# A change to a kernel

A Trainium2 kernel in Tile. Each change is traced through the code before it is run; then its result is given, and at the end why.

## The inputs

From the reference program:

~~~python
D_MODEL = 1024
BATCH = 1
SEQ = 2048
DEPTH = 1
CHUNK = 64
D_MIX = D_MODEL
EPS = 1e-6
NEG = -1e30
ATT_HEAD_DIM = 64
D_ATT = D_MIX // 4
ATT_HEADS = D_ATT // ATT_HEAD_DIM
ATT_LEFT_CHUNKS = 8
ATT_BAND = (ATT_LEFT_CHUNKS + 1) * CHUNK
MAX_REL = 128
N_REL = 2 * MAX_REL + 1
D_ML = D_MIX // 2
ML_HEADS = 4
ML_HEAD_DIM = D_ML // ML_HEADS
ML_CONV = 4
D_CONV = D_MIX - D_ATT - D_ML
CONV_WIDTH = 31
IN_SIZES = (D_ATT, D_ATT, D_ATT, D_ATT,
            D_ML, D_ML, D_ML, D_ML, D_ML,
            ML_HEADS, ML_HEADS,
            D_CONV, D_CONV, D_CONV)
D_IN = 4 * D_ATT + 5 * D_ML + 2 * ML_HEADS + 3 * D_CONV
kernel_name = "hybrid_chunk_attn_mlstm_conformer_conv"
_first_inputs = setup_inputs
_narrow_inputs = setup_inputs
~~~

The reference program's inputs, by name, type and shape:

~~~text
x: float32 [1, 2048, 1024]
norm_g: float32 [1, 1024]
w_in: float32 [1, 1024, 4360]
att_q_g: float32 [1, 64]
att_k_g: float32 [1, 64]
att_rel_bias: float32 [1, 4, 257]
ml_qk_conv_w: float32 [1, 4, 1024]
ml_qk_conv_b: float32 [1, 1024]
ml_b_i: float32 [1, 4]
ml_b_f: float32 [1, 4]
ml_out_g: float32 [1, 512]
cv_dw_w: float32 [1, 31, 256]
cv_dw_b: float32 [1, 256]
cv_ln_g: float32 [1, 256]
cv_ln_b: float32 [1, 256]
w_out: float32 [1, 1024, 1024]
~~~

## The kernel

This version passes the check below. Parts that the changes do not touch are left out, as marked.

~~~python
import collections
from contextlib import ExitStack
import concourse.bass as bass
import concourse.tile as tile
from concourse import mybir
from concourse.masks import make_identity
from concourse._compat import with_exitstack
F32 = mybir.dt.float32
F32R = mybir.dt.float32r
AF = mybir.ActivationFunctionType
ALU = mybir.AluOpType
AX = mybir.AxisListType
P = 128
S = 2048
D = 1024
TQ = 512
NQ = S // TQ
NB = TQ // P
KT = D // P
CS = 0.25 * 128.0 ** -0.5
# ... lines 21 to 31 stand in the diff
PLAN = ([("kv", TM, 8)] + [(f"c{a}{j}", CM, 2) for j in range(2) for a in "ba"]
# ... lines 33 to 42 stand in the diff
for _n, _k, _c in PLAN:
    PIECES[_n] = list(range(_at, _at + _c))
    _at += _c
NPIECE = _at
GATED = set(PIECES["qg"])
def order_of(q):
    return [f"out{i}" for i in range(8)] if q == NQ else (LATER if q else FIRST) + TAIL
LOG = None
@with_exitstack
def kernel_body(ctx: ExitStack, tc: tile.TileContext, x, xT, wp, wq, norm_g, qg, kg, bias, far,
                       mcw, mcb, gb, ml_g, cvw, cvb, ln_g, ln_b, out):
    nc = tc.nc
    PE, V, A, G = nc.tensor, nc.vector, nc.scalar, nc.gpsimd
    free = {"V": 0.0, "A": 0.0, "G": 0.0, "D": 0.0}
    wrote, read, grain = {}, {}, {}
    class Pool:
        def __init__(self, name, bufs, space=None):
            self.bufs, self.rings = bufs, {}
            self.pool = ctx.enter_context(tc.tile_pool(name=name, bufs=bufs, **({"space": space} if space else {})))
        def old(self, tag, bufs=None):
            ring = self.rings.get(tag, [])
            bufs = bufs or self.bufs
            return max([v for k, v in ends[ring[-bufs]].items()] + [0.0]) if len(ring) >= bufs else 0.0
        def tile(self, shape, dt, name, tag, bufs=None, cut=None, **k):
            t = self.pool.tile(shape, dt, name=name, tag=tag, **({"bufs": bufs} if bufs else {}), **k)
            n = t.tensor.name
            ends[n] = {"old": self.old(tag, bufs)}
            wrote[n, -1] = ends[n]["old"]
            if cut:
                grain[n] = cut
            self.rings.setdefault(tag, []).append(n)
            return t
    ends = collections.defaultdict(dict)
    const = Pool("const", 1)
    wpool = Pool("wpool", 2)
    dram = Pool("dram", 1, bass.MemoryType.DRAM)
    xpool = Pool("xpool", 2)
    io = Pool("io", 2)
    sl = Pool("sl", 2)
    sm = Pool("sm", 3)
    ps_mm = Pool("ps_mm", 2, bass.MemoryType.PSUM)
    ps_s = Pool("ps_s", 1, bass.MemoryType.PSUM)
    ps_t = Pool("ps_t", 2, bass.MemoryType.PSUM)
    ps_o = Pool("ps_o", 1, bass.MemoryType.PSUM)
    def ctile(shape, name, dt=F32):
# ... lines 88 to 102 stand in the diff
    mhalf = ctile([P, 16], "mhalf")
    G.memset(mhalf, -0.5)
    gx = ctile([P, KT], "gx")
# ... lines 106 to 120 left out
        dma(out=gqk, in_=qg.partition_broadcast(P))
        dma(out=kg_t, in_=kg.partition_broadcast(P))
        V.scalar_tensor_tensor(out=gqk, in0=gqk, scalar=0.125, in1=kg_t, op0=ALU.mult, op1=ALU.mult)
        dma(out=cvw_t, in_=cvw)
        V.tensor_scalar_mul(cvw_t, cvw_t, 0.5)
        dma(out=cvb_t, in_=cvb)
        dma(out=bias_t, in_=bias.rearrange("h p k -> p h k"))
        dma(out=far_t, in_=far.partition_broadcast(P))
        G.memset(bias_t[0:64, :, 192:256], NEG)
        dma(out=gb_t, in_=gb.partition_broadcast(P))
        dma(out=mcw_t, in_=mcw)
        dma(out=mcb_t, in_=mcb)
        dma(out=mlg, in_=ml_g)
        V.tensor_scalar_mul(mlg, mlg, 0.5)
        dma(out=lng, in_=ln_g)
        dma(out=lnb, in_=ln_b)
# ... lines 137 to 154 left out
    clk = {"t": 0.0, "tap": 0.0}
# ... lines 156 to 163 left out
        at = ap.offset % pitch
# ... lines 165 to 168 left out
    def busy(*aps):
        return max([max(read.get(k, 0.0), wrote.get(k, 0.0)) for ap in aps for k in keys(ap)]
                   + [wrote.get((ap.tensor.name, -1), 0.0) for ap in aps] + [0.0])
# ... lines 172 to 186 left out
    class Engine:
        def __init__(self, eng, key):
            self.eng, self.key = eng, key
        def __getattr__(self, name):
            fn = getattr(self.eng, name)
            def call(*a, **k):
                i = fn(*a, **k)
                aps = [v for v in a if isap(v)]
                out_ = [k["out"]] if "out" in k else aps[:1]
                aps = aps if "out" in k else aps[1:]
                acc = [k["accum_out"]] if isap(k.get("accum_out")) else []
# ... lines 198 to 217 left out
    V, A, G = Engine(V, "V"), Engine(A, "A"), Engine(G, "G")
    def dma(out, in_):
        start = max(clk["t"], rdy(in_), busy(out), free["D"])
        free["D"] = start + 4 * size(out) * out.shape[0] / 330e3
        was_read(in_, free["D"] + 1.0)
        was_written(out, free["D"] + 2.2)
        nc.sync.dma_start(out=out, in_=in_)
# ... lines 225 to 236 left out
    def mm(out_, lhsT, rhs, start, stop, share=1.0):
# ... lines 238 to 244 left out
    def spawn(gen, wait=0.0):
        c = {"g": gen, "r": clk["t"] + wait, "done": False}
        chains.append(c)
        return c
    def step(c):
        try:
            d = next(c["g"])
            c["r"] = clk["t"] + d if isinstance(d, (int, float)) else rdy(*d)
        except StopIteration:
            c["done"] = True
            chains.remove(c)
    def pace():
        while taps and free["V"] <= clk["t"] and clk["t"] - clk["tap"] >= TAP:
            clk["tap"] = clk["t"]
            fn, i = taps.pop(0)
            fn(i)
    def tick():
        for c in list(chains):
            if not c["done"] and c["r"] <= clk["t"]:
                step(c)
# ... lines 265 to 270 stand in the diff
                    if not c["done"]:
                        step(c)
                pace()
            else:
                t = min([c["r"] for c in chains] + ([until] if until is not None else []))
                if taps and free["V"] < t:
                    t = min(t, max(free["V"], clk["tap"] + TAP) + 0.01)
                stall(max(t, clk["t"] + 0.01), what)
                pace()
    def need(*aps, what=""):
        t = max([rdy(*aps)] + [wrote.get((ap.tensor.name, -1), 0.0) for ap in aps])
        if t > clk["t"]:
            wait_for(lambda: clk["t"] >= t, what or aps[0].tensor.name, t)
# ... lines 284 to 299 left out
    seq = [i for q, u in order for i in PIECES[u]]
# ... lines 301 to 303 left out
    st = {"raw": 0, "next": 0, "used": 0, "at": 0, "lag": 0}
    raws = {}
    late = []
    box = {}
    def cols(i):
        return 528 if i in GATED else 512
    ring = []
    def ring_free():
        return len(ring) < WB or ring[-WB]()
    def new_w(i, j):
        flat = wpool.tile([P, 1056], F32R, name=f"w_{i}", tag="w", bufs=WB)
# ... lines 315 to 331 stand in the diff
    def feeder():
        while st["next"] < len(seq):
            j = st["next"]
            i = seq[j]
            raw_fetch()
            while late and rdy(late[0][1]) <= clk["t"]:
                keep(*late.pop(0))
            if not ring_free():
                yield 0.1
            elif not fresh[j]:
# ... lines 342 to 345 left out
                dma(out=f(w), in_=f(kept[i]))
                ready[j] = w
                st["next"] += 1
            elif j not in raws or rdy(raws[j]) > clk["t"] or free["A"] > clk["t"] + 1.0:
                yield 0.1
            else:
                w = new_w(i, j)
                raw = raws.pop(j)
# ... lines 354 to 359 stand in the diff
    def spent(n=1):
        for _ in range(n):
            ready.pop(st["used"])
            st["used"] += 1
    def next_unit(name):
        q, u = order[st["at"]]
        assert u == name, (u, name)
        st["at"] += 1
        return u
    def piece(j):
        wait_for(lambda: j in ready, "piece")
        need(ready[j])
# ... lines 372 to 378 stand in the diff
        ps = ps_mm.tile([P, 512], F32, name=f"pmm_{u}", tag="mm")
# ... lines 380 to 387 stand in the diff
        n = 264 if gated else 512
        step_ = 2 if gated else 1
        j0 = st["used"]
        ps = ps_new(u)
        c = slice(b * P, (b + 1) * P)
        i = 0
        for k in range(KT):
            w = piece((st["used"] if b == NB - 1 else j0 + k // step_))
            w = w[:, :, (k % step_) * n:(k % step_ + 1) * n] if gated else w
            need(xt[:, :, k, c])
            for s_, m_ in PASS:
                mm(ps[:, 0:n], xt[:, s_, k, c], w[:, m_, :], i == 0, i == 3 * KT - 1)
# ... lines 400 to 404 left out
    def cm(xt, u, ks=None):
        next_unit(u)
        ps = ps_new(u)
        i = 0
        for k in range(KT):
            w = piece(st["used"]).rearrange("p a (k c) -> p a k c", k=4)
            if ks is not None:
                wait_for(lambda: k in ks, f"{u} k{k}")
            need(xt[:, :, k, :])
            for s_, m_ in PASS:
                mm(ps, w[:, s_, k % 4, :], xt[:, m_, k, :], i == 0, i == 3 * KT - 1)
                i += 1
                tick()
            if k % 4 == 3:
                spent()
        return ps
    def split_to(mt, k, src):
        A.copy(out=mt[:, 0, k, :], in_=src)
        yield (mt[:, 0, k, :],)
        V.tensor_tensor(out=mt[:, 1, k, :], in0=src, in1=f(mt[:, 0, k, :]), op=ALU.subtract)
    done = set()
    def x_first(xt):
        rs = sm.tile([P, NB], F32, name="xrs", tag="xrs", bufs=2)
        ss = sm.tile([P, 2 * NB], F32, name="xss", tag="xss", bufs=1)
        xs = [io.tile([P, D], F32, name="xs", tag="io", padded_shape=[P, 1056]) for _ in range(2)]
        big = io.tile([P, 2, D], F32, name="xbig", tag="og", bufs=1, cut=D)
        xs += [big[:, i, :] for i in range(2)]
        for b in range(NB):
# ... lines 433 to 439 stand in the diff
            t = xs[b]
            yield (t,)
# ... lines 442 to 454 stand in the diff
            for hk in range(2):
                yield from bank_wait()
                pt, pt_ = bank("pxt")
# ... lines 458 to 473 stand in the diff
            yield max(0.0, busy(big) - clk["t"])
            for i in range(2):
                dma(out=big[:, i, :], in_=x[q * TQ + (b + i) * P:q * TQ + (b + i + 1) * P, :])
            for i in range(2):
                t = big[:, i, :]
                while rdy(t) > clk["t"] or ps_s.old("s") > clk["t"]:
                    yield max(0.05, max(rdy(t), ps_s.old("s")) - clk["t"])
                dump = ps_s.tile([P, D], F32, name="pdump", tag="s")
                A.activation(out=dump, in_=t, func=AF.Square, accum_out=ss[:, b + i:b + i + 1])
        yield (ss,)
# ... lines 484 to 490 stand in the diff
        yield from bank_wait()
# ... lines 492 to 506 stand in the diff
                t = xk[k - 2]
                yield (t, rb)
                yield max(0.0, busy(xt[:, 0, k - 2, :]) - clk["t"])
# ... lines 510 to 544 stand in the diff
    def do_kv(q, xt):
        next_unit("kv")
        cs = []
        for b in range(NB):
# ... lines 549 to 583 stand in the diff
        pend = []
        items = []
        qc = None
        att = [spawn(scores(q, items, pend)), spawn(attend(q, pend, ao))]
# ... lines 588 to 593 stand in the diff
        qb = q * NB + b
        n = min(qb + 1, 5)
# ... lines 596 to 604 left out
        pss = ps_s.tile([P, 1024], F32, name="pss", tag="s")
        o_ = off
        for (c_, w_) in pieces:
# ... lines 608 to 614 stand in the diff
        if n == 5:
            V.memset(pss[64:128, off:off + 64], NEG)
        if lo:
            nf = sm.tile([P, 1], F32, name="nf", tag="nf")
            V.tensor_tensor_reduce(out=pr[:, 0:lo], in0=pss[:, off:off + lo],
# ... lines 620 to 622 left out
        V.tensor_tensor_reduce(out=pr[:, lo:nk], in0=pss[:, off + lo:off + nk],
                               in1=bias_t[:, h, 256 - nk + lo:256],
                               scale=-1.0, scalar=first, op0=ALU.add, op1=ALU.min, accum_out=nm)
        return pr, nm, n, qb
    def scores(q, items, pend):
        for i in range(4 * NB):
            while not items or len(pend) >= DEPTH:
# ... lines 630 to 639 stand in the diff
            spawn(soft(entry, pr[:, 0:n * P], nm, li))
    def soft(entry, pr, nm, li):
        yield (nm, pr)
        A.activation(out=pr, in_=pr, func=AF.Exp, scale=-1.0, bias=nm, accum_out=li)
        yield (li, pr)
        V.reciprocal(out=li, in_=li)
        V.tensor_scalar(out=pr, in0=pr, scalar1=li, scalar2=None, op0=ALU.mult)
        entry["ok"] = True
    def attend(q, pend, ao):
        pair = []
        for i in range(4 * NB):
            while not pend or not pend[0]["ok"]:
                yield 0.15
            e = pend[0]
            pr, n, qb, b_, h_ = e["pr"], e["n"], e["qb"], e["b"], e["h"]
# ... lines 655 to 661 stand in the diff
                yield from bank_wait()
                pt, pt_ = bank("ptp")
                for t in range(a0, a1):
                    tp(pt[:, t - a0, :], pr[:, t * P:(t + 1) * P])
                if eng is A:
                    A.copy(out=pT[:, a0:a1, :], in_=pt[:, 0:a1 - a0, :])
                else:
# ... lines 669 to 674 stand in the diff
                for t in range(n):
                    for hh in range(2):
# ... lines 677 to 682 stand in the diff
    def do_v(q, xt, vt):
        next_unit("v")
        for b in range(NB):
            ps = tm(xt, "v", b)
            A.copy(out=vt[:, :, b, 0:128], in_=ps.rearrange("p (h c) -> p h c", h=4))
            ps_done(ps)
    def gates(q, gt, FR, dd, cols, dec):
        fr = gt[:, 4:8, :].rearrange("p h b -> p (h b)")
# ... lines 691 to 696 stand in the diff
        yield (z,)
        V.tensor_scalar(out=z2, in0=z, scalar1=2.0, scalar2=None, op0=ALU.add)
        V.reciprocal(out=z2, in_=z2)
        V.tensor_tensor(out=z, in0=z, in1=z2, op=ALU.mult)
        V.tensor_tensor(out=z2, in0=z, in1=z, op=ALU.mult)
        V.tensor_scalar(out=pp, in0=z2, scalar1=1.0 / 17, scalar2=None, op0=ALU.mult)
        for j in (15, 13, 11, 9, 7, 5, 3):
            V.scalar_tensor_tensor(out=pp, in0=pp, scalar=1.0 / j, in1=z2, op0=ALU.add, op1=ALU.mult)
        V.scalar_tensor_tensor(out=pp, in0=pp, scalar=1.0, in1=z, op0=ALU.add, op1=ALU.mult)
        V.tensor_scalar(out=z, in0=fr, scalar1=0.0, scalar2=None, op0=ALU.min)
# ... lines 707 to 717 stand in the diff
        V.tensor_tensor_scan(out=rb, data0=rf, data1=zrow, initial=0.0, op0=ALU.add, op1=ALU.add)
        V.tensor_tensor(out=rc, in0=rc, in1=rb, op=ALU.subtract)
        V.tensor_tensor_scan(out=rcm, data0=rc, data1=rc, initial=NEG, op0=ALU.max, op1=ALU.max)
        yield (rcm, rb)
        yield from bank_wait()
        pt, pt_ = bank("ptr")
        tp(pt[0:1, 0, 0:NR], rcm[:, 127:128], NR)
        tp(pt[0:1, 0, NR:2 * NR], rb[:, 127:128], NR)
        row = sm.tile([1, 5, NR], F32, name="row", tag="row", bufs=1)
        V.tensor_copy(out=row[:, 0:2, :], in_=pt[0:1, 0, 0:2 * NR].rearrange("p (a b) -> p a b", a=2))
# ... lines 728 to 735 left out
        V.tensor_copy(out=m0.rearrange("p (h b) -> p h b", h=4), in_=mst[:, :, 0:NB])
        nx = row[:, 4, :]
        V.tensor_tensor(out=nx, in0=row[:, 0, :], in1=m0, op=ALU.max)
        V.tensor_scalar(out=nx, in0=nx, scalar1=-1.0, scalar2=None, op0=ALU.mult)
        dr = row[:, 2, :]
        V.tensor_tensor(out=dr, in0=m0, in1=nx, op=ALU.add)
        A.activation(out=dr, in_=dr, func=AF.Exp)
        yield (row,)
        dma(out=dd, in_=dr)
        dma(out=dec, in_=dd[0, :].partition_broadcast(P))
        yield from bank_wait()
        pt, pt_ = bank("ptc")
        tp(pt[0:NR, 0, 0:1], m0, 1)
        tp(pt[0:NR, 0, 1:2], nx, 1)
# ... lines 750 to 756 stand in the diff
        A.activation(out=rf, in_=rc, func=AF.Exp, bias=col[:, 1:2])
        yield (R2,)
        dma(out=FR, in_=R2)
        V.tensor_tensor(out=rb, in0=R2[:, 0, :], in1=rb, op=ALU.subtract)
        A.activation(out=rb, in_=rb, func=AF.Exp)
        yield (R,)
        yield from bank_wait()
        pt, pt_ = bank("ptw")
        for i, r in enumerate((rc, rf, rb)):
# ... lines 766 to 771 stand in the diff
    def do_o(q, xt):
        next_unit("o")
        og = io.tile([P, NB, 512], F32, name="og", tag="og", bufs=1, cut=P)
        for b in range(NB):
            ps = tm(xt, "o", b)
            A.activation(out=og[:, b, :], in_=ps, func=AF.Tanh, scale=0.5)
            ps_done(ps)
# ... lines 779 to 788 stand in the diff
        for j in range(3):
            V.scalar_tensor_tensor(out=acc, in0=raw[:, j:j + 512], scalar=mcw_t[:, i, j:j + 1], in1=acc,
                                   op0=ALU.mult, op1=ALU.add)
        G.tensor_copy(out=mch[:, i, :], in_=raw[:, 512:515])
        yield (acc,)
# ... lines 794 to 806 stand in the diff
        yield (dt, cols)
        for b in range(NB):
            V.scalar_tensor_tensor(out=dt[:, b, :], in0=dt[:, b, :], scalar=cols[:, 0, h, b:b + 1],
# ... lines 810 to 816 stand in the diff
        yield (k2,)
        yield from bank_wait()
        pk, pk_ = bank("pk")
        for b in range(NB):
            tp(pk[:, b, :], k2[:, b * P:(b + 1) * P])
        V.tensor_tensor(out=kw, in0=pk, in1=cols[:, 1, h, :].unsqueeze(2).to_broadcast([P, NB, P]),
                        op=ALU.mult)
        shut(pk_)
        while "q2" not in hb or "og" not in box:
            yield 0.5
        q2 = hb["q2"]
        og = box["og"]
        yield (q2, dt, iw)
        yield from bank_wait()
        pS, pS_ = bank("pS")
        for b in range(NB):
            c = slice(b * P, (b + 1) * P)
            mm(pS[:, b, :], k2[:, c], q2[:, c], True, True)
        V.scalar_tensor_tensor(out=dt, in0=pS, scalar=CS, in1=dt, op0=ALU.mult, op1=ALU.mult)
# ... lines 836 to 842 stand in the diff
            c = slice(b * P, (b + 1) * P)
            vv = vt[:, h, b, :]
            yield (dt, iw, kw, cst[h])
            while ps_o.old("o") > clk["t"] or rdy(dt, iw, kw, cst[h]) > clk["t"]:
                yield max(0.05, max(ps_o.old("o"), rdy(dt, iw, kw, cst[h])) - clk["t"])
            pp = ps_o.tile([P, 2, 256], F32, name="pp", tag="o")
            pu, ph = pp[:, 0, :], pp[:, 1, :]
            mm(pu[:, 0:129], kw[:, b, :], vv, True, True)
            mm(ph[:, 0:129], dt[:, b, :], vv, True, False)
            mm(ph[:, 0:129], iw[:, c], cst[h], False, True)
            V.scalar_tensor_tensor(out=cst[h], in0=cst[h], scalar=dec[:, h * NB + b:h * NB + b + 1],
                                   in1=pu[:, 0:129], op0=ALU.mult, op1=ALU.add)
            rd = sm.tile([P, 1], F32, name="rd", tag="rd")
            em = cols[:, 2, h, b:b + 1]
            V.tensor_scalar(out=rd, in0=ph[:, 128:129], scalar1=-1.0, scalar2=em, op0=ALU.mult, op1=ALU.max)
            V.scalar_tensor_tensor(out=rd, in0=ph[:, 128:129], scalar=em, in1=rd, op0=ALU.max, op1=ALU.max)
            V.reciprocal(out=rd, in_=rd)
            hm = og[:, b, hs]
# ... lines 861 to 867 stand in the diff
        yield (rs,)
        for b in range(NB):
            A.activation(out=og[:, b, hs], in_=og[:, b, hs], func=AF.Copy, scale=rs[:, b:b + 1])
        hb["want"] = True
        while ("z", h) not in box:
            yield 0.3
        yield (og[:, :, hs],)
        yield from bank_wait()
        pt, pt_ = bank("pto")
        for b in range(NB):
            tp(pt[:, b, :], og[:, b, hs])
        gz = box.pop(("z", h))
        V.scalar_tensor_tensor(out=gz, in0=pt.rearrange("p a b -> p (a b)"), scalar=mlg[:, h:h + 1], in1=gz,
                               op0=ALU.mult, op1=ALU.mult)
        shut(pt_)
# ... lines 883 to 904 stand in the diff
        ua = io.tile([P, 1056], F32, name="cvu", tag="io", cut=544)
        u = ua[:, 0:544]
        acc = ua[:, 544:1056]
# ... lines 908 to 913 stand in the diff
            A.activation(out=acc, in_=u[:, CW - 1:CW + 511], func=AF.Identity, scale=cvw_t[:, j, CW - 1:CW],
                         bias=cvb_t[:, j:j + 1])
            yield (acc,)
            taps.extend([(tap, i) for i in range(CW - 1)])
            box["taps", j] = True
        def tap(i):
            V.scalar_tensor_tensor(out=acc, in0=u[:, i:i + 512], scalar=cvw_t[:, j, i:i + 1], in1=acc,
                                   op0=ALU.mult, op1=ALU.add)
        spawn(first())
        return acc, u
    def ln_chain(convs, mt):
        while taps or not box.get(("taps", 1)) or not box.get(("taps", 0)):
# ... lines 926 to 931 left out
        for b in range(NB):
            yield from bank_wait()
# ... lines 934 to 942 left out
            rs = sm.tile([P, 1], F32, name="brs", tag="brs")
# ... lines 944 to 948 left out
        for j in range(2):
            while ("cz", j) not in box:
                yield 0.3
            yield (y[0], y[1])
            yield from bank_wait()
# ... lines 954 to 958 left out
            A.activation(out=t, in_=pt, func=AF.Tanh, scale=lng[:, j:j + 1], bias=lnb[:, j:j + 1])
            A.activation(out=u, in_=pt, func=AF.Identity, scale=lng[:, j:j + 1], bias=lnb[:, j:j + 1])
# ... lines 961 to 972 stand in the diff
        ps_done(ps)
        box[key] = t
    def att_gate(g, ps, ao):
# ... lines 976 to 1000 stand in the diff
    init_state()
    xks = None
    lnc = None
    for q in range(NQ):
        convs, heads, att, kdeps, gc = [], [], [], [], None
# ... lines 1006 to 1012 stand in the diff
                kdeps = do_kv(q, xt)
            elif u[:2] == "cb":
                if lnc:
                    wait_for(lambda: lnc["done"])
                convs.append(do_conv(q, xt, int(u[2]), xks))
            elif u == "qg":
                gt = sm.tile([P, 8, NB], F32, name="gt", tag="gt", bufs=1)
                ao = io.tile([P, 2, TQ], F32, name="ao", tag="ao", bufs=1)
                att = do_qg(q, xt, gt, ao, kdeps)
                cols_ = sm.tile([P, 3, 4, NB], F32, name="cols", tag="cols", bufs=2)
                dec = sm.tile([P, 4 * NB], F32, name="dec", tag="dec", bufs=2)
                FR = dram.tile([4 * NB, 2, P], F32, name="fr", tag="fr", bufs=2)
                dd = dram.tile([1, 4 * NB], F32, name="dd", tag="dd", bufs=2)
                gc = spawn(gates(q, gt, FR, dd, cols_, dec))
            elif u == "v":
                vt = io.tile([P, 4, NB, 129], F32, name="vt", tag="vt", bufs=1)
                G.memset(vt.rearrange("p h b c -> p (h b) c")[:, :, 128:129], 1.0)
                do_v(q, xt, vt)
            elif u == "o":
# ... lines 1032 to 1037 stand in the diff
                if h == 0:
                    box["mT"] = (xtile(f"mT_{q}"), q, set())
                heads.append(do_head(q, xt, h, vt, gc, cols_, dec, FR, heads[-1] if heads else None))
                if h == 3:
                    lnc = spawn(ln_chain(convs, box["mT"]))
            elif u[0] == "z":
                hb = heads[int(u[1])]
                wait_for(lambda: "want" in hb, u)
                step(spawn(gate(cm(xt, u), "gz", ("z", int(u[1])))))
            elif u[:2] == "cz":
                step(spawn(gate(cm(xt, u), "cz", (u[:2], int(u[2])))))
            elif u[:2] == "az":
# ... lines 1050 to 1062 stand in the diff
def _columns():
    import numpy as np
    o = np.cumsum([0, 256, 256, 256, 256, 512, 512, 512, 512, 512, 4, 4, 256, 256, 256])
    aq, ak, av, az, mq, mk, mv, mo, mz, mi, mf, ca, cb, cz = (int(v) for v in o[:14])
    r = np.arange
    c = {"kv": r(ak, ak + 512), "qg": np.concatenate([r(aq, aq + 256), r(mi, mi + 8)]), "v": r(mv, mv + 512),
         "o": r(mo, mo + 512)}
    for h in range(4):
        for n, b in (("mk", mk), ("mq", mq), ("z", mz)):
            c[f"{n}{h}"] = r(b + P * h, b + P * h + P)
    for j in range(2):
        for n, b in (("cb", cb), ("ca", ca), ("cz", cz), ("az", az)):
            c[f"{n}{j}"] = r(b + P * j, b + P * j + P)
    return c
def kernel(**inputs):
# ... lines 1078 to 1087 left out
    wp = np.zeros((NPIECE, P, 512), np.float32)
    for n, kind, _ in PLAN:
        w = w_out[:, :, P * int(n[3:]):P * int(n[3:]) + P] if n.startswith("out") else w_in[:, :, sel[n]]
        if n == "qg":
            wq = w.reshape(4, 2, P, 264).transpose(0, 2, 1, 3).reshape(4, P, 528)
# ... lines 1093 to 1118 left out
    for name, a in arrays.items():
        a = np.ascontiguousarray(a)
        feed[f"in_{name}"] = a
        args.append(nc.dram_tensor(f"in_{name}", a.shape, _mybir.dt.from_np(a.dtype),
                                   kind="ExternalInput").ap())
    args.append(nc.dram_tensor("out_0", (D, S), F32, kind="ExternalOutput").ap())
# ... lines 1125 to 1128 left out
~~~

## The check

Each version is built for the chip and then run in the instruction-level simulator with its race detector on. The run must end, and the outputs must be finite and agree with the reference within bounds. A version can fail by a data race, a semaphore race, a deadlock, NaN or inf, wrong values, a read of memory that it has not written, or a refusal by the build. The simulator fills memory that was never written with NaN and refuses most reads of bytes that still belong to an earlier tile. Tile gives a tile its slot at its first write; tiles of one tag take their slots in the order in which the code first writes them, while other ready work may be reordered; a deadlock over slots is found when the kernel is built. The race detector takes semaphore waits and drains, with what follows from them, as order. Queue order serves between TensorE's matmuls and transposes, except in the row-tile case below; on another engine it does not order a compute instruction's write after an earlier compute instruction's read, whatever the distance. It also counts as data races, when nothing orders them, two engines on one PSUM bank and 32-partition quadrant, reads included; two matmuls from different row tiles of one tiling mode into one bank and quadrant; and two Pool instructions in which different Q7 cores both read or both write the same 16 partitions, the cores being counted from each operand's start partition. A wait on an engine's compute instruction covers its earlier compute instructions. Most reads of SBUF or PSUM bytes last written under another tensor's name are refused, padding included.

## Change 1, to the kernel above

~~~diff
--- before.py
+++ after.py
@@ -21,11 +21,11 @@
 EPS = 1e-6
 NEG = -1e30
 CW = 31
-WB = 12
-LAG = 5
-XB, HB, AB, MB = 5, 4, 2, 1
-PTB, QSB, PRB = 2, 1, 3
+WB = 10
+LAG = 4
 DEPTH = 3
+SLOTS = {"X": (5, 512), "W": (4, 528), "H": (5, 512), "A": (2, 512), "M": (1, 516), "Q": (1, 768), "B": (2, 256), "R": (3, 640),
+         "T": (2, 640)}
 TAP = 1.2
 SEM = 0.12
 TM, CM = "tm", "cm"
@@ -33,10 +33,10 @@
         + [("qg", TM, 4), ("v", TM, 8), ("o", TM, 8)]
         + [(f"{n}{h}", CM, 2) for n in ("mk", "mq", "z") for h in range(4)]
         + [(f"{n}{j}", CM, 2) for n in ("az", "cz") for j in range(2)] + [(f"out{i}", CM, 2) for i in range(8)])
-FIRST = ["kv", "cb0", "ca0", "cb1", "ca1", "qg", "v", "o"]
-LATER = ["out0", "out1", "out2", "cb0", "ca0", "out3", "kv", "out4", "cb1", "ca1", "qg", "out5", "v", "out6", "o",
-         "out7"]
-TAIL = ["mk0", "mq0", "mk1", "mq1", "z0", "mk2", "mq2", "z1", "mk3", "mq3", "z2", "az0", "az1", "z3", "cz0", "cz1"]
+FIRST = ["kv", "cb0", "ca0", "cb1", "ca1", "qg", "v", "mk0", "mq0", "o", "mk1", "mq1"]
+LATER = ["out0", "out1", "out2", "cb0", "ca0", "out3", "kv", "out4", "cb1", "ca1", "qg", "out5", "v", "mk0", "mq0", "o",
+         "out6", "mk1", "mq1", "out7"]
+TAIL = ["z0", "mk2", "mq2", "z1", "mk3", "mq3", "az0", "az1", "z2", "cz0", "cz1", "z3"]
 KIND = {n: k for n, k, _ in PLAN}
 PIECES = {}
 _at = 0
@@ -88,15 +88,35 @@
         return const.tile(shape, dt, name=name, tag=name)
     def f(ap):
         return ap.bitcast(F32)
-    def slot(name, n, dt=F32, tag="H"):
-        return sl.tile([P, n], dt, name=name, tag=tag, bufs={"X": XB, "H": HB, "A": AB, "M": MB}[tag],
-                       padded_shape=[P, 516 if tag == "M" else 512])
+    in_use = {t: [] for t in SLOTS}
+    def can(tag):
+        u = in_use[tag]
+        return len(u) < SLOTS[tag][0] or u[-SLOTS[tag][0]] is None
+    def slot(name, n, dt=F32, tag="X"):
+        assert can(tag), (name, tag)
+        bufs, words = SLOTS[tag]
+        t = sl.tile([P, n], dt, name=name, tag=tag, bufs=bufs, padded_shape=[P, words])
+        in_use[tag].append(t.tensor.name)
+        return t
+    def drop(*aps):
+        for ap in aps:
+            for u in in_use.values():
+                if ap.tensor.name in u:
+                    u[u.index(ap.tensor.name)] = None
+    def take(name, n, dt=F32, tag="X"):
+        while not can(tag):
+            yield 0.1
+        return slot(name, n, dt, tag)
+    def grab(name, n, dt=F32, tag="X"):
+        wait_for(lambda: can(tag), f"slot {name}")
+        return slot(name, n, dt, tag)
     def xtile(name):
         return xpool.tile([P, 2, KT, TQ], F32R, name=name, tag="xT", cut=TQ)
     ident_0 = slot("ident_0", P)
     make_identity(nc, ident_0)
     ident_r = ctile([P, P], "ident_r", F32R)
     V.tensor_copy(out=ident_r, in_=ident_0)
+    drop(ident_0)
     ident = f(ident_r)
     ones = ctile([P, P], "ones")
     G.memset(ones, 1.0)
@@ -265,6 +285,7 @@
         pace()
     def wait_for(cond, what="", until=None):
         while not cond():
+            assert clk["t"] < 4000.0, what
             run = [c for c in chains if c["r"] <= clk["t"]]
             if run:
                 for c in run:
@@ -315,17 +336,16 @@
         ring.append(lambda: j < st["used"] and (not fresh[j] or i in kept))
         return flat[:, 0:2 * cols(i)].rearrange("p (a c) -> p a c", a=2)
     def raw_fetch():
-        while st["raw"] < min(len(seq), st["next"] + st["lag"]) and ring_free():
+        while st["raw"] < min(len(seq), st["next"] + st["lag"]):
             j = st["raw"]
             if fresh[j]:
-                flat = wpool.tile([P, 1056], F32, name=f"rw_{j}", tag="w", bufs=WB, cut=528)
-                ring.append(lambda: st["next"] > j + 1)
-                for a in range(2):
-                    i = seq[j + a]
-                    raw = flat[:, a * 528:a * 528 + cols(i)]
-                    dma(out=raw, in_=wq[i - PIECES["qg"][0]] if i in GATED else wp[i])
-                    raws[j + a] = raw
-            st["raw"] += 2
+                tag = "H" if 4 <= j < 8 else "W"
+                if not can(tag):
+                    return
+                i = seq[j]
+                raws[j] = slot(f"rw_{j}", cols(i), tag=tag)
+                dma(out=raws[j], in_=wq[i - PIECES["qg"][0]] if i in GATED else wp[i])
+            st["raw"] += 1
     def keep(i, w):
         kept[i] = dram.tile([P, 2, cols(i)], F32R, name=f"wk_{i}", tag=f"wk_{i}")
         dma(out=f(kept[i]), in_=f(w))
@@ -354,6 +374,7 @@
                 (V.tensor_copy if j < 8 and j % 2 else A.copy)(out=w[:, 0], in_=raw)
                 (V if j < 8 and j % 2 == 0 else G).tensor_tensor(out=w[:, 1], in0=raw, in1=f(w[:, 0]),
                                                                  op=ALU.subtract)
+                drop(raw)
                 ready[j] = w
                 late.append((i, w))
                 st["next"] += 1
@@ -372,7 +393,7 @@
         return ready[j]
     held = []
     def ps_new(u):
-        wait_for(lambda: len(held) < 2, f"evac before {u}")
+        wait_for(lambda: len(held) < 2 or held[-2] is None, f"evac before {u}")
         t = ps_mm.old("mm")
         if t > clk["t"]:
             wait_for(lambda: clk["t"] >= t, f"evac before {u}", t)
@@ -380,8 +401,7 @@
         held.append(ps.tensor.name)
         return ps
     def ps_done(ps):
-        assert held[0] == ps.tensor.name
-        held.pop(0)
+        held[held.index(ps.tensor.name)] = None
     PASS = ((0, 0), (0, 1), (1, 0))
     def tm(xt, u, b):
         gated = u == "qg"
@@ -433,7 +453,7 @@
             dma(out=xs[b], in_=x[b * P:(b + 1) * P, :])
             if b == 0:
                 dma(out=gx, in_=norm_g)
-            st["lag"] = (4, 6, 8, 8)[b]
+            st["lag"] = (4, 8, 8, 8)[b]
             raw_fetch()
         st["lag"] = LAG
         for b in range(NB):
@@ -442,13 +462,15 @@
             dump = ps_s.tile([P, D], F32, name="pdump", tag="s")
             A.activation(out=dump[:, 0:512], in_=t[:, 0:512], func=AF.Square, scale=1.0 / 32,
                          accum_out=ss[:, 2 * b:2 * b + 1])
-            V.scalar_tensor_tensor(out=slot("xsq", 512), in0=t[:, 512:D], scalar=1.0 / D, in1=t[:, 512:D],
+            sq = yield from take("xsq", 512)
+            drop(sq)
+            V.scalar_tensor_tensor(out=sq, in0=t[:, 512:D], scalar=1.0 / D, in1=t[:, 512:D],
                                    op0=ALU.mult, op1=ALU.mult, accum_out=ss[:, 2 * b + 1:2 * b + 2])
             G.tensor_scalar(out=rs[:, b:b + 1], in0=ss[:, 2 * b:2 * b + 1], scalar1=ss[:, 2 * b + 1:2 * b + 2],
                             scalar2=EPS, op0=ALU.add, op1=ALU.add)
             G.tensor_tensor(out=rs[:, b:b + 1], in0=rs[:, b:b + 1], in1=mhalf[:, 0:1], op=ALU.pow)
             yield (rs,)
-            dg = slot("dg", 512, tag="X")[:, 0:P]
+            dg = yield from take("dg", P)
             A.activation(out=dg, in_=ident, func=AF.Copy, scale=rs[:, b:b + 1])
             yield (dg,)
             c = slice(b * P, (b + 1) * P)
@@ -458,16 +480,20 @@
                 for k in range(4):
                     mm(pt[:, k, :], t[:, (4 * hk + k) * P:(4 * hk + k + 1) * P], dg, True, True)
                 ks = slice(4 * hk, 4 * hk + 4)
-                xb = slot("xb", 512, tag="X").rearrange("p (a b) -> p a b", a=4)
+                xb = (yield from take("xb", 512)).rearrange("p (a b) -> p a b", a=4)
                 V.tensor_tensor(out=xb, in0=pt, in1=gx[:, ks].unsqueeze(2).to_broadcast([P, 4, P]), op=ALU.mult)
                 shut(pt_)
                 A.copy(out=xt[:, 0, ks, c], in_=xb)
                 V.tensor_tensor(out=xt[:, 1, ks, c], in0=xb, in1=f(xt[:, 0, ks, c]), op=ALU.subtract)
+                drop(xb)
+            drop(dg)
             done.add((0, b))
-            if b == 1:
-                yield 0.1
+            if b == 0:
                 load_consts()
-    def x_stat(q, rs):
+    def x_stat(q, rs, heads):
+        while not all(hb["c"]["done"] for hb in heads):
+            yield 0.3
+        box.pop("og", None)
         ss = sm.tile([P, NB], F32, name="xss4", tag="xss4", bufs=1)
         big = io.tile([P, 2, D], F32, name="xbig", tag="og", bufs=1, cut=D)
         for b in range(0, NB, 2):
@@ -484,7 +510,7 @@
         rsqrt(rs, ss, 1.0 / D, EPS, NB)
         done.add(("rs", q))
     def x_next(q, xt, rs, lnc, ks):
-        dg = slot("dg", 512, tag="A").rearrange("p (a b) -> p a b", a=4)
+        dg = (yield from take("dg", 512, tag="A")).rearrange("p (a b) -> p a b", a=4)
         for i in range(NB):
             A.activation(out=dg[:, i, :], in_=ident, func=AF.Copy, scale=rs[:, i:i + 1])
         yield (dg,)
@@ -492,15 +518,14 @@
         pr, pr_ = bank("prs")
         for b in range(NB):
             mm(pr[:, b, :], ones, dg[:, b, :], True, True)
-        rb = slot("rb", 512, tag="A")
+        rb = yield from take("rb", 512, tag="A")
         A.copy(out=rb, in_=pr.rearrange("p a b -> p (a b)"))
         shut(pr_)
+        drop(dg)
         xk = []
         for k in range(KT + 2):
             if k < KT:
-                while k > 2 and not lnc["done"]:
-                    yield 0.2
-                xk.append(slot("xk", 512, tag="X"))
+                xk.append((yield from take("xk", 512)))
                 yield max(0.0, busy(xk[-1]) - clk["t"])
                 dma(out=xk[-1], in_=xT[k * P:(k + 1) * P, q * TQ:(q + 1) * TQ])
             if k > 1:
@@ -510,35 +535,40 @@
                 V.scalar_tensor_tensor(out=t, in0=t, scalar=gx[:, k - 2:k - 1], in1=rb, op0=ALU.mult, op1=ALU.mult)
                 yield (t,)
                 yield from split_to(xt, k - 2, t)
+                drop(t)
                 ks.add(k - 2)
+        drop(rb)
     def norm_heads(raw, name):
-        sq = slot(name + "s", 256, tag="X")
+        sq = yield from take(name + "s", 256)
         A.activation(out=sq, in_=raw, func=AF.Square)
         yield (sq,)
         ss = sm.tile([P, 4], F32, name=name + "ss", tag="ass")
         V.tensor_reduce(out=ss, in_=sq.rearrange("p (h d) -> p h d", d=64), axis=AX.X, op=ALU.add)
+        drop(sq)
         rs = sm.tile([P, 4], F32, name=name + "rs", tag="ars")
         rsqrt(rs, ss, 1.0 / 64, EPS, 4)
         yield (rs,)
         n3 = raw.rearrange("p (h d) -> p h d", d=64)
         V.tensor_tensor(out=n3, in0=n3, in1=rs.unsqueeze(2).to_broadcast([P, 4, 64]), op=ALU.mult)
     def k_chain(q, b, ps):
-        raw = sl.tile([P, 256], F32, name="kr", tag="qkr")
+        raw = yield from take("kr", 256, tag="B")
         A.copy(out=raw, in_=ps[:, 0:256])
         A.copy(out=vR[:, (q * NB + b) % 8, :], in_=ps[:, 256:512])
         ps_done(ps)
         yield from norm_heads(raw, "k")
         n3 = raw.rearrange("p (h d) -> p h d", d=64)
         yield (raw,)
-        stk = slot("kstk", 512, F32R, "X").rearrange("p (a b) -> p a b", a=4)
+        stk = (yield from take("kstk", 512, F32R)).rearrange("p (a b) -> p a b", a=4)
         A.copy(out=stk[:, :, 0:64], in_=n3)
         yield (stk,)
         V.tensor_tensor(out=stk[:, :, 64:128], in0=n3, in1=f(stk[:, :, 0:64]), op=ALU.subtract)
+        drop(raw)
         yield (stk,)
         yield from bank_wait()
         pt, pt_ = bank("ptk", F32R)
         for h in range(4):
             tp(pt[:, h, :], stk[:, h, :])
+        drop(stk)
         pos = (q * NB + b) % 8
         A.copy(out=kT[:, :, pos * P:(pos + 1) * P], in_=pt)
         shut(pt_)
@@ -549,35 +579,39 @@
             if not q:
                 wait_for(lambda: (q, b) in done, f"x{b}")
             cs.append(spawn(k_chain(q, b, tm(xt, "kv", b))))
+            step(cs[-1])
             tick()
         return cs
     def q_chain(q, b, ps, gt, items, deps):
-        raw = sl.tile([P, 256], F32, name="qr", tag="qkr")
+        raw = yield from take("qr", 256, tag="B")
         A.copy(out=raw, in_=ps[:, 0:256])
         V.tensor_tensor(out=gt[:, :, b], in0=ps[:, 256:264], in1=gb_t, op=ALU.add)
         ps_done(ps)
+        box["gt"] = box.get("gt", 0) + 1
         yield from norm_heads(raw, "q")
         n3 = raw.rearrange("p (h d) -> p h d", d=64)
         V.tensor_tensor(out=n3, in0=n3, in1=gqk.unsqueeze(1).to_broadcast([P, 4, 64]), op=ALU.mult)
         yield (raw,)
-        stk = sl.tile([P, 4, 192], F32R, name="qstk", tag="qstk", bufs=QSB)
+        stk = (yield from take("qstk", 768, F32R, "Q")).rearrange("p (a b) -> p a b", a=4)
         A.copy(out=stk[:, :, 0:64], in_=n3)
         yield (stk,)
         V.tensor_tensor(out=stk[:, :, 64:128], in0=n3, in1=f(stk[:, :, 0:64]), op=ALU.subtract)
         V.tensor_copy(out=stk[:, :, 128:192], in_=f(stk[:, :, 0:64]))
+        drop(raw)
         yield (stk,)
         while not all(c["done"] for c in deps) or len(items) > 5:
             yield 0.3
         qT = []
         for v_ in range(2):
+            t = (yield from take(f"qT{v_}", 512, F32R)).rearrange("p (a b) -> p a b", a=4)
             yield from bank_wait()
-            t = slot(f"qT{v_}", 512, F32R, "X").rearrange("p (a b) -> p a b", a=4)
             pt, pt_ = bank("ptq", F32R)
             for h in range(4):
                 tp(pt[:, h, :], stk[:, h, 64 * v_:64 * v_ + P])
             A.copy(out=t, in_=pt)
             shut(pt_)
             qT.append(t)
+        drop(stk)
         items.extend([(b, h, qT) for h in range(4)])
     def do_qg(q, xt, gt, ao, kdeps):
         next_unit("qg")
@@ -588,6 +622,7 @@
         for b in range(NB):
             ps = tm(xt, "qg", b)
             qc = spawn(q_chain(q, b, ps, gt, items, list(kdeps) + ([qc] if qc else [])))
+            step(qc)
             tick()
         return att
     def att_s(q, b, h, qT):
@@ -608,7 +643,7 @@
             for v_ in range(2):
                 mm(pss[:, o_:o_ + w_], qT[v_][:, h, :], kT[:, h, c_:c_ + w_], v_ == 0, v_ == 1)
             o_ += w_
-        pr = sl.tile([P, 640], F32, name="pr", tag="pr", bufs=PRB)
+        pr = slot("pr", 640, tag="R")
         nm = sm.tile([P, 1], F32, name="nm", tag="nm")
         lo = max(0, nk - 256)
         first = -NEG
@@ -630,10 +665,12 @@
                 yield 0.2
             b, h, qT = items[0]
             yield (qT[0], qT[1])
-            while ps_s.old("s") > clk["t"]:
+            while ps_s.old("s") > clk["t"] or not can("R"):
                 yield max(0.05, ps_s.old("s") - clk["t"])
             items.pop(0)
             pr, nm, n, qb = att_s(q, b, h, qT)
+            if h == 3:
+                drop(*qT)
             li = sm.tile([P, 1], F32, name="li", tag="li", bufs=4)
             entry = {"pr": pr, "n": n, "qb": qb, "b": b, "h": h, "ok": False}
             pend.append(entry)
@@ -655,7 +692,7 @@
             if h_ == 0:
                 po_ = ps_o.tile([P, 2, P], F32, name="po", tag="po")
             yield (pr,)
-            pT = sl.tile([P, 5, P], F32, name="pT", tag="pT", bufs=PTB)
+            pT = (yield from take("pT", 640, tag="T")).rearrange("p (a b) -> p a b", a=5)
             for (a0, a1, eng) in ((0, min(n, 3), A), (3, n, V)):
                 if a1 <= a0:
                     continue
@@ -669,6 +706,7 @@
                     V.tensor_copy(out=pT[:, a0:a1, :], in_=pt[:, 0:a1 - a0, :])
                 shut(pt_)
             pend.pop(0)
+            drop(pr)
             pair.append(pT)
             if h_ % 2:
                 yield (pair[0], pair[1])
@@ -677,6 +715,7 @@
                         c = (h_ - 1 + hh) * 64
                         mm(po_[64 * hh:64 * hh + 64, h_ // 2, :], vR[:, (qb + 1 - n + t) % 8, c:c + 64],
                            pair[hh][:, t, :], t == 0, t == n - 1, share=0.5)
+                drop(*pair)
                 pair.clear()
             if h_ == 3:
                 A.copy(out=ao[:, :, b_ * P:(b_ + 1) * P], in_=po_)
@@ -691,6 +730,10 @@
         z = sm.tile([P, 16], F32, name="gz_", tag="gz_", bufs=1)
         z2 = sm.tile([P, 16], F32, name="gz2", tag="gz2", bufs=1)
         pp = sm.tile([P, 16], F32, name="gpp", tag="gpp", bufs=1)
+        while box.get("gt", 0) < NB:
+            yield 0.2
+        box["gt"] = 0
+        yield (gt,)
         V.tensor_scalar(out=z, in0=fr, scalar1=-1.0, scalar2=None, op0=ALU.mult)
         V.tensor_tensor(out=z, in0=z, in1=fr, op=ALU.min)
         A.activation(out=z, in_=z, func=AF.Exp)
@@ -707,11 +750,13 @@
         V.scalar_tensor_tensor(out=fr, in0=pp, scalar=-2.0, in1=z, op0=ALU.mult, op1=ALU.add)
         NR = 4 * NB
         yield (fr,)
+        R_ = yield from take("R", 512)
+        R2_ = yield from take("R2", 256)
         yield from bank_wait()
         pt, pt_ = bank("ptg")
         tp(pt[0:NR, 0, :], gt[:, 0:4, :].rearrange("p h b -> p (h b)"))
         tp(pt[0:NR, 1, :], fr)
-        R = sm.tile([NR, 4, P], F32, name="R", tag="R", bufs=1)
+        R = R_[0:NR, :].rearrange("p (a b) -> p a b", a=4)
         V.tensor_copy(out=R[:, 0:2, :], in_=pt[0:NR, 0:2, :])
         shut(pt_)
         rc, rf, rb, rcm = (R[:, i, :] for i in range(4))
@@ -750,7 +795,7 @@
         col = sm.tile([NR, 2], F32, name="col", tag="col", bufs=1)
         V.tensor_copy(out=col, in_=pt[0:NR, 0, 0:2])
         shut(pt_)
-        R2 = sm.tile([NR, 2, P], F32, name="R2", tag="R2", bufs=1)
+        R2 = R2_[0:NR, :].rearrange("p (a b) -> p a b", a=2)
         V.tensor_scalar(out=R2[:, 0, :], in0=rcm, scalar1=col[:, 0:1], scalar2=-1.0,
                         op0=ALU.max, op1=ALU.mult)
         A.activation(out=R2[:, 1, :], in_=R2[:, 0, :], func=AF.Exp, bias=col[:, 0:1])
@@ -766,6 +811,7 @@
             tp(pt[:, 0, i * NR:(i + 1) * NR], r, NR)
         V.tensor_copy(out=cols, in_=pt[:, 0, 0:3 * NR].rearrange("p (a h b) -> p a h b", a=3, h=4))
         shut(pt_)
+        drop(R_, R2_)
     def plus_one(t):
         yield (t,)
         V.tensor_scalar(out=t, in0=t, scalar1=1.0, scalar2=None, op0=ALU.add)
@@ -779,10 +825,10 @@
             spawn(plus_one(og[:, b, :]))
         return og
     def conv_silu(ps, i, hb, key):
-        raw = slot("mraw", 516, tag="M")
+        raw = yield from take("mraw", 516, tag="M")
         G.tensor_copy(out=raw[:, 0:3], in_=mch[:, i, :])
         A.copy(out=raw[:, 3:515], in_=ps)
-        acc = slot("macc", 512, tag="A")
+        acc = yield from take("macc", 512, tag="A")
         A.activation(out=acc, in_=ps, func=AF.Identity, scale=mcw_t[:, i, 3:4], bias=mcb_t[:, i:i + 1])
         ps_done(ps)
         yield (raw, acc)
@@ -794,13 +840,15 @@
         A.activation(out=raw[:, 0:512], in_=acc, func=AF.Tanh, scale=0.5)
         yield (raw,)
         V.scalar_tensor_tensor(out=acc, in0=raw[:, 0:512], scalar=1.0, in1=acc, op0=ALU.add, op1=ALU.mult)
+        drop(raw)
         hb[key] = acc
     def head_chain(q, h, hb, vt, gc, cols, dec, FR, before):
-        while not gc["done"] or before and "free" not in before:
-            yield 0.5
+        while not gc["done"] or before and "dt" not in before:
+            yield 0.3
         yield (FR,)
-        iw = slot("iw", TQ)
-        dt = slot("dt", TQ).rearrange("p (a b) -> p a b", a=4)
+        iw = yield from take("iw", TQ, tag="H")
+        dt = (yield from take("dt", TQ, tag="H")).rearrange("p (a b) -> p a b", a=4)
+        hb["dt"] = True
         yield max(0.0, busy(iw, dt) - clk["t"])
         for v_, t in ((0, dt), (1, iw.rearrange("p (a b) -> p a b", a=4))):
             dma(out=t, in_=FR[h * NB:(h + 1) * NB, v_, :].partition_broadcast(P))
@@ -810,7 +858,7 @@
                                    in1=mask, op0=ALU.add, op1=ALU.min)
         yield (dt,)
         A.activation(out=dt, in_=dt, func=AF.Exp)
-        kw = slot("kw", TQ).rearrange("p (a b) -> p a b", a=4)
+        kw = (yield from take("kw", TQ, tag="H")).rearrange("p (a b) -> p a b", a=4)
         while "k2" not in hb:
             yield 0.5
         k2 = hb["k2"]
@@ -836,7 +884,7 @@
         shut(pS_)
         V.scalar_tensor_tensor(out=iw, in0=q2, scalar=CS, in1=iw, op0=ALU.mult, op1=ALU.mult)
         ss = sm.tile([P, NB], F32, name="mss", tag="mss")
-        hb["taken"] = True
+        drop(k2, q2)
         mt = box["mT"]
         hs = slice(h * P, (h + 1) * P)
         for b in range(NB):
@@ -861,7 +909,7 @@
             V.scalar_tensor_tensor(out=hm, in0=ph[:, 0:128], scalar=rd, in1=hm, op0=ALU.mult, op1=ALU.mult)
             yield (hm,)
             A.activation(out=kw[:, b, :], in_=hm, func=AF.Square, accum_out=ss[:, b:b + 1])
-        hb["free"] = True
+        drop(iw, dt, kw)
         rs = sm.tile([P, NB], F32, name="mrs", tag="mrs")
         yield (ss,)
         rsqrt(rs, ss, 1.0 / P, 4.0 * EPS, NB)
@@ -883,22 +931,17 @@
         yield (gz,)
         k = h if h < 3 else 5
         yield from split_to(mt[0], k, gz)
+        drop(gz)
         mt[2].add(k)
     def do_head(q, xt, h, vt, gc, cols, dec, FR, before):
         hb = {}
         hb["c"] = spawn(head_chain(q, h, hb, vt, gc, cols, dec, FR, before))
-        ps = cm(xt, f"mk{h}")
-        if before:
-            wait_for(lambda: "taken" in before, "k slot")
-        a = spawn(conv_silu(ps, 4 + h, hb, "k2"))
-        step(a)
-        ps = cm(xt, f"mq{h}")
-        wait_for(lambda: a["done"], "q slot")
-        step(spawn(conv_silu(ps, h, hb, "q2")))
+        step(spawn(conv_silu(cm(xt, f"mk{h}"), 4 + h, hb, "k2")))
+        step(spawn(conv_silu(cm(xt, f"mq{h}"), h, hb, "q2")))
         return hb
     def do_conv(q, xt, j, ks=None):
         pb = cm(xt, f"cb{j}", ks)
-        t = slot("cvt", 512, tag="X")
+        t = grab("cvt", 512)
         A.activation(out=t, in_=pb, func=AF.Tanh, scale=0.5)
         ps_done(pb)
         pa = cm(xt, f"ca{j}")
@@ -908,6 +951,7 @@
         G.tensor_copy(out=u[:, 0:CW - 1], in_=cvh[:, j, :])
         V.scalar_tensor_tensor(out=u[:, CW - 1:CW + 511], in0=t, scalar=1.0, in1=pa, op0=ALU.add, op1=ALU.mult)
         ps_done(pa)
+        drop(t)
         def first():
             yield (u,)
             G.tensor_copy(out=cvh[:, j, :], in_=u[:, 512:512 + CW - 1])
@@ -961,12 +1005,14 @@
             shut(pt_)
             yield (t, u)
             V.scalar_tensor_tensor(out=t, in0=t, scalar=1.0, in1=u, op0=ALU.add, op1=ALU.mult)
-            V.scalar_tensor_tensor(out=t, in0=t, scalar=0.5, in1=box.pop(("cz", j)), op0=ALU.mult, op1=ALU.mult)
+            cz = box.pop(("cz", j))
+            V.scalar_tensor_tensor(out=t, in0=t, scalar=0.5, in1=cz, op0=ALU.mult, op1=ALU.mult)
+            drop(cz)
             yield (t,)
             yield from split_to(mt[0], 6 + j, t)
             mt[2].add(6 + j)
     def gate(ps, name, key):
-        t = slot(name, 512, tag="X")
+        t = yield from take(name, 512)
         A.activation(out=t, in_=ps, func=AF.Tanh, scale=0.5)
         yield (t,)
         V.scalar_tensor_tensor(out=t, in0=t, scalar=1.0, in1=ps, op0=ALU.add, op1=ALU.mult)
@@ -976,25 +1022,32 @@
         yield from gate(ps, "az", ("az", g))
         t = box.pop(("az", g))
         V.scalar_tensor_tensor(out=ao[:, g, :], in0=t, scalar=0.5, in1=ao[:, g, :], op0=ALU.mult, op1=ALU.mult)
+        drop(t)
         yield (ao,)
         mt = box["mT"]
         yield from split_to(mt[0], 3 + g, ao[:, g, :])
         mt[2].add(3 + g)
-    def finish(i, ps, xr, q):
+    def finish(i, ps, q):
+        while ("xr", q, i) not in box:
+            yield 0.1
+        xr = box.pop(("xr", q, i))
+        yield (xr,)
         V.tensor_tensor(out=xr, in0=ps, in1=xr, op=ALU.add)
         ps_done(ps)
         yield (xr,)
         dma(out=out[i * P:(i + 1) * P, q * TQ:(q + 1) * TQ], in_=xr)
+        drop(xr)
     def out_unit(i):
-        if i + 1 < KT:
-            fetch_x(i + 1)
+        fetch_x(i)
         ps = cm(box["mt"][0], f"out{i}", box["mt"][2])
-        step(spawn(finish(i, ps, box["xr"].pop(0), box["mt"][1])))
+        step(spawn(finish(i, ps, box["mt"][1])))
     def fetch_x(i):
-        q = box["mt"][1]
-        xr = slot("xr", 512)
+        spawn(fetching(i, box["mt"][1]))
+    def fetching(i, q):
+        xr = yield from take("xr", 512)
+        yield max(0.0, busy(xr) - clk["t"])
         dma(out=xr, in_=xT[i * P:(i + 1) * P, q * TQ:(q + 1) * TQ])
-        box.setdefault("xr", []).append(xr)
+        box["xr", q, i] = xr
     xt = xtile("xT_0")
     spawn(x_first(xt))
     spawn(feeder())
@@ -1006,7 +1059,7 @@
         for u in order_of(q):
             if u == "cb0" and q + 1 < NQ:
                 nrs = sm.tile([P, NB], F32, name="xrs", tag="xrs", bufs=2)
-                box["stat"] = spawn(x_stat(q + 1, nrs))
+                box["stat"] = spawn(x_stat(q + 1, nrs, box.get("heads", [])))
             if u.startswith("out"):
                 out_unit(int(u[3:]))
             elif u == "kv":
@@ -1032,6 +1085,7 @@
                 if "stat" in box:
                     st_ = box.pop("stat")
                     wait_for(lambda: st_["done"], "stat")
+                box.pop("og", None)
                 box["og"] = do_o(q, xt)
             elif u[:2] == "mk":
                 h = int(u[2])
@@ -1050,13 +1104,12 @@
                 if u == "az0":
                     wait_for(lambda: all(c["done"] for c in att), "attention")
                 step(spawn(att_gate(int(u[2]), cm(xt, u), ao)))
-        wait_for(lambda: all("free" in hb for hb in heads), "heads")
         box["mt"] = box["mT"]
+        box["heads"] = heads
         if q + 1 < NQ:
             xt = xtile(f"xT_{q + 1}")
             xks = set()
             spawn(x_next(q + 1, xt, nrs, lnc, xks))
-        fetch_x(0)
     for u in order_of(NQ):
         out_unit(int(u[3:]))
     wait_for(lambda: not chains, "end")
~~~

### Trace

1. Hunks in diff order.
- Constants: WB 12 to 10; `SLOTS` replaces XB, HB, AB, MB and the old per-tag counts; units are reordered (mk0, mq0, mk1, mq1 move around o).
- `slot`, `can`, `take`, `grab`, `drop`: host bookkeeping per tag of `sl`; ident_0 moves to X.
- `wait_for` gains an assert; `raw_fetch` uses tags W and H; `held` becomes a list with None.
- x_first, x_next, norm_heads, k_chain, q_chain: take and drop; x_stat waits for the earlier heads.
- scores and attend: tags R and T. gates: R and R2 move to X, plus a wait on `box["gt"]`.
- conv_silu, head_chain, do_head, do_conv, gate, finish, fetching: the same discipline; the "taken" and "free" waits go.
- Main loop: `box.pop("og", None)`, `box["heads"]`.

2. Space per partition. `w` loses 2 x 4224 = 8448 bytes. W adds 4 x 2112 = 8448. H adds 2048. R and R2 leave `sm`: 2048 + 1024. B, Q, R and T equal the old qkr, qstk, pr and pT. The net is about 1 KiB less, so space holds.

3. Does `can` bound the live tiles? `u[-SLOTS[tag][0]] is None` means the tile five back in X was dropped. By induction every older one was dropped too, so at most five undropped X tiles exist, the new one included. A dropped tile has all its accesses issued, so a first write, even one delayed by a yield after `take`, always finds a slot that earlier code frees. This needs every drop to follow the last use.

4. Drops against last uses.
- `drop(sq)` in x_first stands before the write, but no yield lies between, so no other take enters.
- dg drops after both matmul groups; xb after the subtract; `raw` in k_chain and q_chain after the last read of n3; stk after the transposes.
- qT drops at `h == 3`, after att_s issued its matmuls. pr drops in attend after `tp`, guarded by `pend[0]["ok"]`, so soft has finished with it.
- pT drops after the pair's matmuls. k2 and q2 drop after `iw` is formed from q2; pS read both earlier. iw, dt and kw drop after the b loop.
- R_ and R2_ drop after the last `tp`; `dma(out=FR, in_=R2)` is earlier.
- xr drops after its output DMA. cz, gz and the az tile drop after their last read.
No early drop is left.

5. New views. R is `R_[0:NR, :]`, 16 partitions from 0. R[:, 0:2] comes from pt, and rb, rcm, rc, rf are written before the final transposes. R2 is written in both halves before the DMA. The rows 16 to 127 are never read. The widest conv_silu tap reads raw[2:514], inside the written 0:515. Operands keep partition 0 and their engines.

6. Question: can head 0 pick up an old og, now that mk0 precedes o? The condition is `"q2" not in hb or "og" not in box`. For q = 0, 1, 2 x_stat pops og as soon as the earlier heads are done. Those are done before out0 ends, because cm waits `k in ks` for all eight k, and head 3 adds k = 5 as its last statement. x_stat is spawned at cb0, after out2. For q = 3 there is no x_stat. After mq0, `step(spawn(conv_silu(...)))` runs one step only, so q2 is not yet set, and the next unit runs `box.pop("og", None)` with no tick between. The old og is gone before any head can see it.

7. Question: may a head multiply og before `plus_one` added 1? That depends on host order. plus_one for b = 0 is spawned three projection blocks (72 matmuls) before box["og"] appears. For b = 3 it waits only the tanh, while the head must poll, run pS, two V operations and three earlier b trips. The margin is microseconds; the printed lines give no faster path.

8. The removed wait on "free". It had kept vt, ao, og and mT safe. The next cb0 comes after out0, which waits for all heads (step 6). G.memset on vt at "v" is later still. mT_1 is made at mk0 while out6 and out7 still read mT_0, but the first write of mT_1 is a split_to after a z, az or cz unit, and all of those follow out7. A slot is given at first write, so mT_0's last reads are already issued. out_unit reads box["mt"], which the new box["mT"] does not change.

9. H ring by hand. FIRST: raws 4 to 7 take four slots and drop. Head 0: iw0, dt0; head 1: iw1, dt1; kw0 falls among them, five in all. Then kw1 needs iw0 dropped, which head 0 does after its loop, needing nothing from head 1. Head 2 is spawned only after z0, whose wait is "want" of head 0, so kw0 exists and kw1 polls every 0.1. Then iw2 looks at dt0 (dropped), dt2 at iw1 (head 1 finishes) if kw0 was taken after iw1, else at kw0 (dropped). With iw3, dt3 ahead of kw2, kw2 looks at kw1, dropped because mk3 follows z1. No cycle.

10. mk1's conv_silu takes M, then waits for k2 of head 0; mq1 waits on M; z0 waits first for "want" of head 0, and in `LATER` it is out7 that can wait in ps_new on `held[-2]`. Head 0 needs only og and its banks, so it drops k2 and q2 and all resume. dg and rb come after z3, when head 3 has dropped; rb drops before kv can finish.

11. X ring. The multi-slot holders are q_chain's two qT and gates' R_ then R2_. Either of these two would lock on its own tile only if four other takes slipped in between its two. gates asks for R2_ in the same step as R_ and then every 0.1, and `len(items) > 5` holds q_chain back. cz and gz wait on chains or units that need no later X tile; xr can wait on a unit that does, as out0 waits for head 3's gz, and would lock too if four other takes slipped in between. Only such an interleaving could trip the 4000 assert; nothing printed forces it.

12. PSUM and gt. `held[-2] is None` means the tile two back has had its readers issued, matching ps_mm's two buffers. gates now waits until all four q_chains wrote gt. Raw weight tiles drop after both splits read them. Semaphores remain Tile's own.

13. Forecast: no certain fault was found. The riskiest new access is head 0's og, closed by `box.pop("og", None)` before do_o and by the single step of conv_silu. The leftover risk is a host lock over X slots, or the plus_one timing. A pass is expected.

Verdict before the run: it passes the check (chance of passing: 77 in 100).

### Result

The version passed the check.

## Why change 1 passed

A near version deadlocked:

~~~text
DeadlockException: Deadlock detected!
Tile xbig_3058 (needed by I-3060, InstDMACopy from kernel.py::244) is waiting for a slot of tag 'og' of pool 'io' (bufs=1); all of that tag's slots are held by og_1678.
Tile vt_6565 (needed by I-6566, InstMemset from kernel.py::213) is waiting for a slot of tag 'vt' (without tag= or offset=, a tile's tag is its name) of pool 'io' (bufs=1); all of that tag's slots are held by vt_3812.
Tile cvu_5914 (needed by I-5915, InstTensorCopy from kernel.py::213) is waiting for a slot of tag 'io' of pool 'io' (bufs=2); all of that tag's slots are held by cvu_3145, cvu_3518.
[cut]
~~~

From that version to this one (the hunks that bear on the fault; 5 others are left out):

~~~diff
--- before.py
+++ after.py
@@ -488,10 +489,10 @@
             drop(dg)
             done.add((0, b))
-            if b == 1:
-                yield 0.1
+            if b == 0:
                 load_consts()
     def x_stat(q, rs, heads):
         while not all(hb["c"]["done"] for hb in heads):
             yield 0.3
+        box.pop("og", None)
         ss = sm.tile([P, NB], F32, name="xss4", tag="xss4", bufs=1)
         big = io.tile([P, 2, D], F32, name="xbig", tag="og", bufs=1, cut=D)
@@ -1080,4 +1086,5 @@
                     st_ = box.pop("stat")
                     wait_for(lambda: st_["done"], "stat")
+                box.pop("og", None)
                 box["og"] = do_o(q, xt)
             elif u[:2] == "mk":
~~~

The easiest break is a stale `og`. `LATER` now puts mk0 and mq0 before o, so head 0's test `"q2" not in hb or "og" not in box` can succeed on the previous q's tile while `do_o` is still running its blocks, before `box["og"]` is assigned. `og` has one slot, shared with `xbig`. `x_stat` writes `xbig` earlier in code order, so its first write needs the old og released, while the new head's accesses keep that tile alive. A single-slot tile read again after its successor was requested can make a cycle.

The near version shows it: "Tile xbig_3058" waits, and "all of that tag's slots are held by og_1678". The vt and cvu waits are likely consequences; the message is cut and does not name the head's access.

Two added lines close it. `box.pop("og", None)` in `x_stat`, after the earlier heads are done, removes the tile at q = 1 and 2, well before mk0. The pop before `box["og"] = do_o(q, xt)` covers q = 3, which has no `x_stat`. There conv_silu has had one `step` since mq0, so q2 is not set. Heads then wait for the new og. The rule is from the code, confirmed by the message. The other differing lines were not run apart.

On a chip. No chip run of this version is shown, and a pass in the simulator leaves that open.

The trace in hindsight. The forecast was right. Step 6 decided it: it asked whether head 0 could pick up an old og and closed that with the two pops. Its words "x_stat is spawned at cb0, after out2" are false for q = 0, where `FIRST` puts cb0 right after kv and no og exists to pop. Step 11's "The multi-slot holders are q_chain's two qT and gates' R_ then R2_" is false: `x_first` holds dg while taking xb, and `x_next` can hold three xk tiles. Step 8's "It had kept vt, ao, og and mT safe" is too wide: a head set "free" right after its loop over b, before it scaled and transposed og and split into mT, and no head touches ao. Steps 7 and 11 rested partly on timing and on interleavings judged unlikely; the pass settles both for this kernel's own trace order only.

To carry over. When units are reordered so that a consumer chain starts before its producer unit, check that a shared entry such as `box["og"]` cannot still name the last round's tile, above all when its tag has one slot that another tile also claims.
